# A change to a kernel

A Trainium2 kernel in Tile. Each change is traced through the code before it is run; then its result is given, and at the end why.

## The inputs

From the reference program:

~~~python
D_MODEL = 1024
BATCH = 1
SEQ = 256
DEPTH = 2
DEC_BATCH = 8
DEC_SEQ = 1
PAST_LEN = 256
PAGE_SIZE = 128
N_A_LAYERS = DEPTH // 2
N_B_LAYERS = DEPTH - N_A_LAYERS
S5_GROUP = 16
S5_GROUPS = D_MODEL // S5_GROUP
S5_STATE = 64
DT_MIN = 1e-3
DT_MAX = 1e-1
D_FF = 4 * D_MODEL
HEAD_DIM = 64
N_Q_HEADS = D_MODEL // HEAD_DIM
N_KV_HEADS = 4
Q_PER_KV = N_Q_HEADS // N_KV_HEADS
N_BRANCH = 3
CMP_BLOCK = 32
SEL_BLOCK = 64
N_SEL = 16
WINDOW = 512
CMP_HIDDEN = 4 * HEAD_DIM
Q_BLOCK = 64
ROPE_THETA = 10000.0
RMS_EPS = 1e-6
FORCE_SCORE = 1e3
kernel_name = 's5_nsa_yoco_decoder_step'
~~~

The reference program's inputs, by name, type and shape:

~~~text
x_prompt: float32 [1, 256, 1024]
x_sample: float32 [8, 1, 1024]
cache_cmp_kv: float32 [20, 128, 2, 4, 64]
cache_slc_kv: float32 [20, 128, 2, 4, 64]
cache_win_kv: float32 [8, 256, 2, 4, 64]
state_s5: float32 [1, 8, 64, 64, 2]
page_table: int32 [8, 2]
norm_mix: float32 [2, 1024]
norm_mlp: float32 [2, 1024]
w_up: float32 [2, 1024, 4096]
w_down: float32 [2, 4096, 1024]
s5_a_re: float32 [1, 64, 64]
s5_a_im: float32 [1, 64, 64]
s5_log_dt: float32 [1, 64]
s5_b_re: float32 [1, 64, 64, 16]
s5_b_im: float32 [1, 64, 64, 16]
s5_c_re: float32 [1, 64, 16, 64]
s5_c_im: float32 [1, 64, 16, 64]
s5_d: float32 [1, 1024]
s5_w_glu: float32 [1, 1024, 2048]
kv_norm: float32 [1024]
w_kv: float32 [1024, 1536]
k_norm: float32 [3, 64]
cmp_pos: float32 [2, 32, 64]
cmp_w1: float32 [2, 2048, 256]
cmp_w2: float32 [2, 256, 64]
nsa_w_in: float32 [1, 1024, 1072]
q_norm: float32 [1, 64]
nsa_w_o: float32 [1, 1024, 1024]
~~~

## The kernel

This version passes the check below. Parts that the changes do not touch are left out, as marked.

~~~python
import math
from contextlib import ExitStack
import numpy as np
import concourse.bass as bass
import concourse.tile as tile
from concourse import mybir
from concourse.masks import make_identity
NEG = -1e30
def _rope_tab(pos):
    f = np.power(np.float32(10000.0), -np.arange(32, dtype=np.float32) / np.float32(32)).astype(np.float32)
    a = np.asarray(pos, np.float32)[:, None] * f[None]
    c, s = np.cos(a), np.sin(a)
    return np.concatenate([c, c], 1), np.concatenate([-s, s], 1)
def shape_constants():
    p = np.arange(128)
    d = {}
    d["mask4"] = (p[:, None] // 32 == np.arange(4)[None]) * 1.0
    d["tri"] = np.where(p[None, :] <= p[:, None], 0.0, NEG)
    d["bone"] = (p[:, None] // 64 == p[None, :] // 64) / 64.0
    rot = np.zeros((128, 128))
    for m in range(128):
        if m % 64 < 32:
# ... lines 23 to 30 left out
    d["cs256"] = np.stack([np.tile(c[0], 2), np.tile(np.abs(s[0]) * np.sign(s[0][63] if s[0][63] else 1), 2)], 1)
    d["cs256"][:, 1] = np.tile(np.concatenate([s[0][32:], s[0][32:]]), 2)
# ... lines 33 to 58 left out
def small_constants():
    p = np.arange(128)
    t = p % 64 // 16
    return np.concatenate([t[:, None] == t[None], p[:, None] == 16 * np.arange(4)[None],
                           p[:, None] % 16 == np.arange(16)[None],
                           (p // 16 % 2)[:, None] == np.arange(2)[None]], 1).astype(np.float32)
# ... lines 65 to 67 left out
AF = mybir.ActivationFunctionType
ALU = mybir.AluOpType
AX = mybir.AxisListType
PSUM = bass.MemoryType.PSUM
PI = math.pi
EPS = 1e-6
NT = 264
class Ctx:
    pass
def mult(eng, out, a, b):
    eng.tensor_tensor(out, a, b, ALU.mult)
EXPC = (0.4999999403953552, 0.16666419804096222, 0.04166772961616516, 0.008374846540391445, 0.0013859227765351534)
def exp_acc(nc, pool, out, x, shape):
    V = nc.vector
    t, k, r, q = (pool.tile(shape, F32, tag=f"ex{i}", name=f"ex{i}") for i in range(4))
    s2 = pool.tile(shape, I32, tag="ex4", name="ex4")
# ... lines 84 to 93 left out
def rsqrt_steps(nc, pool, out, v, shape, bufs=None):
    V = nc.vector
    y = pool.tile(shape, F32, tag="rs0", name="rs0", bufs=bufs)
    a = pool.tile(shape, F32, tag="rs1", name="rs1", bufs=bufs)
    s = pool.tile(shape, I32, tag="rs2", name="rs2", bufs=bufs)
# ... lines 99 to 109 left out
def rsqrt_bits(nc, pool, out, v, shape, bufs=None):
    for _ in rsqrt_steps(nc, pool, out, v, shape, bufs):
        pass
def together(a, b, nb=1):
    for _ in a:
        for _ in range(nb):
            next(b, None)
    for _ in b:
        pass
F = dict(n=2, o=7, q=4, r=5)
def s5_stage(K, filler):
    nc, A, O = K.nc, K.A, K.O
    ident, ps = K.ident, K.ps
    V, S, G = nc.vector, nc.scalar, nc.gpsimd
    p, sm, tp = K.s5p, K.s5s, K.s5t
    TT = V.tensor_tensor
    def e8(shape, name, dt=F32):
        return K.e8.tile(shape, dt, tag="e8", name=name)
    tl = sm.tile([128, 1], F32, name="tl")
    S.activation(tl, K.ones[:, 0:1], AF.Sin)
    al = sm.tile([128, 3, 32], F32, name="al")
    nc.sync.dma_start(al, A["s5_al"])
    K.ptab = sm.tile([1, 16], I32, name="ptab")
    nc.sync.dma_start(K.ptab, A["page_table"])
    Bl = p.tile([128, 2, 2, 16, 16], F32, name="Bl")
    gB = p.tile([128, 2, 16, 16], F32, name="gB")
    nc.scalar.dma_start(Bl, A["s5_b"])
    nc.scalar.dma_start(gB, A["s5_gain"])
    K.fs = fs = e8([128, 2336], "fs")
# ... lines 139 to 141 left out
    Cl = p.tile([128, 2, 2, 16, 16], F32, name="Cl")
    nc.scalar.dma_start(Cl, A["s5_c"])
    U = e8([128, 2, 8, 2, 73], "U")
# ... lines 145 to 153 left out
    Bb = p.tile([128, 2, 16, 32], F32, name="Bb")
    V.memset(Bb, 0.0)
    Fb = p.tile([128, 4, 2, 16, 32], F32, name="Fb")
    def zero(t, n):
        S.activation(t, K.ones[:, 0:1].to_broadcast([128, n]), AF.Copy, scale=0.0)
# ... lines 159 to 162 left out
    dt = sm.tile([128, 32], F32, name="dt")
    exp_acc(nc, sm, dt, al[:, 2], [128, 32])
    ad = sm.tile([128, 2, 32], F32, name="ad")
    TT(ad, al[:, 0:2], dt.unsqueeze(1).to_broadcast([128, 2, 32]), ALU.mult)
    ard, aid = ad[:, 0], ad[:, 1]
    kf = sm.tile([128, 32], F32, name="kf")
    MAGIC = 12582912.0
    V.tensor_scalar(kf, aid, 1.0 / (2 * PI), MAGIC, ALU.mult, ALU.add)
    V.tensor_scalar(kf, kf, MAGIC, None, ALU.subtract)
    rs = sm.tile([128, 2, 32], F32, name="rs")
# ... lines 173 to 179 left out
    PIF = 3.1415925
    V.tensor_scalar(r, r, PIF, -PIF, ALU.min, ALU.max)
    sc = sm.tile([128, 2, 32], F32, name="sc")
# ... lines 183 to 185 left out
    mag = sm.tile([128, 32], F32, name="mag")
    exp_acc(nc, sm, mag, ard, [128, 32])
    den = sm.tile([128, 32], F32, name="den")
    t0 = sm.tile([128, 32], F32, name="t0")
    t1 = sm.tile([128, 32], F32, name="t1")
    am1 = sm.tile([128, 32], F32, name="am1")
# ... lines 192 to 195 left out
    def table(n, name):
        return tuple(sm.tile([128, n, 2, 2, 16], F32, name=f"{name}{i}") for i in "xrq")
    def swapped(x):
        return x[:, :, :, ::-1]
    def as_mult(T, a, b, act=False):
        x, r_, q_ = (t[:, a:b].rearrange("p k h r s -> p (k h) r s") for t in T)
        n = 2 * (b - a)
        re = x[:, :, 0:1].to_broadcast([128, n, 2, 16])
        if act:
            S.activation(r_, re, AF.Copy)
            S.activation(q_[:, :, 0], x[:, :, 1], AF.Copy, scale=-1.0)
            S.activation(q_[:, :, 1], x[:, :, 1], AF.Copy)
        else:
            V.tensor_copy(r_, re)
            V.tensor_scalar(q_[:, :, 0], x[:, :, 1], -1.0, None, ALU.mult)
            V.tensor_copy(q_[:, :, 1], x[:, :, 1])
    def tmul(T, o, a, y, n):
        x, r_, q_ = T
        w = sm.tile([128, n, 2, 2, 16], F32, tag="tw", name="tw")
        TT(x[:, o:o + n], x[:, a:a + n], r_[:, y:y + 1].to_broadcast([128, n, 2, 2, 16]), ALU.mult)
        TT(w, swapped(x)[:, a:a + n], q_[:, y:y + 1].to_broadcast([128, n, 2, 2, 16]), ALU.mult)
        TT(x[:, o:o + n], x[:, o:o + n], w, ALU.add)
    PT = PX, PR, PQ = table(5, "p")
# ... lines 219 to 223 left out
    t2 = sm.tile([128, 32], F32, name="t2")
# ... lines 225 to 231 left out
    ZR = sm.tile([128, 2, 2, 16], F32, name="ZR")
    ZQ = sm.tile([128, 2, 2, 16], F32, name="ZQ")
# ... lines 234 to 246 left out
    CQ = sm.tile([128, 4, 2, 2, 16], F32, name="CQ")
# ... lines 248 to 252 left out
    def gain(h):
        TT(Bl[:, h], Bl[:, h], gB[:, h].unsqueeze(1).to_broadcast([128, 2, 16, 16]), ALU.mult)
    def big(shape):
        n = int(np.prod(shape[1:]))
        return tp.tile([128, 2048], F32, tag="big", name="big")[:, 0:n]
    def powers_in(h):
        E[h] = e8([128, 2, 16, 4, 16], f"E{h}")
        e3[h] = p.tile([128, 2, 16, 16], F32, tag="e3", name="e3")
# ... lines 261 to 272 left out
    def bbar_block(h):
        for b in range(2):
            hs = slice(64 * b, 64 * b + 64)
            S.activation(Bb[hs, :, :, 16 * b:16 * b + 16], e3[h][hs], AF.Copy)
    def transpose_in(h):
        ET[h] = e8([128, 8, 2, 128], f"ET{h}")
        ETf = ET[h].rearrange("p q r x -> p (q r) x")
        for i in range(0, 16, 4):
            pt = ps("tr")
            for j in range(4):
                q, ri = (i + j) // 2, (i + j) % 2
                nc.tensor.transpose(pt[:, 128 * j:128 * j + 128],
                                    E[h][:, ri, 2 * q:2 * q + 2].rearrange("p a t c -> p (a t c)"), ident)
            S.activation(ETf[:, i:i + 4], pt[:, 0:512].rearrange("p (n x) -> p n x", x=128), AF.Copy)
    St = K.e16.tile([128, 2, 32, 73], F32, tag="e16", name="St")
# ... lines 288 to 308 left out
    def powers_out(h):
        Fc[h] = e8([128, 4, 2, 16, 16], f"Fc{h}")
        sh = [128, 4, 2, 16, 16]
        kb = lambda x: x[:, 1:5, h].unsqueeze(4).to_broadcast(sh)
        TT(Fc[h], Cl[:, h].unsqueeze(1).to_broadcast(sh), kb(PR), ALU.mult)
        w = big(sh).rearrange("p (k r s c) -> p k r s c", k=4, r=2, c=16)
        TT(w, Cl[:, h, ::-1].unsqueeze(1).to_broadcast(sh), kb(PQ), ALU.mult)
        TT(Fc[h], Fc[h], w, ALU.add)
    def expand(h, a, n):
        for b in range(2):
            hs = slice(64 * b, 64 * b + 64)
            S.activation(Fb[hs, :, :, a:a + n, 16 * b:16 * b + 16].rearrange("p k r s c -> p (k r) s c"),
                         Fc[h][hs, :, :, a:a + n].rearrange("p k r s c -> p (k r) s c"), AF.Copy)
    Kb = [None, None]
    dgn = sm.tile([128, 8], F32, name="dgn")
    dsk = sm.tile([128, 8, 16], F32, name="dsk")
# ... lines 325 to 345 left out
    SX = sm.tile([128, 9, 3, 32], F32, name="sx")
    def scan_tables():
        hs2 = lambda t: t.rearrange("p (h s) -> p h s", h=2)
        V.tensor_copy(hs2(SX[:, 1, 1]), PX[:, 4, :, 0])
        V.tensor_copy(hs2(SX[:, 1, 2]), PQ[:, 4, :, 0])
        V.tensor_copy(hs2(SX[:, 1, 0]), PX[:, 4, :, 1])
        for o, n in ((2, 1), (3, 2), (5, 4)):
            x, y = SX[:, o:o + n, 1:3], o - 1
            w = sm.tile([128, 4, 2, 32], F32, tag="tw", name="sw")[:, 0:n]
            TT(x, SX[:, 1:1 + n, 1:3], SX[:, y:y + 1, 1:2].to_broadcast([128, n, 2, 32]), ALU.mult)
            TT(w, SX[:, 1:1 + n, 2:0:-1], SX[:, y:y + 1, 0:3:2].to_broadcast([128, n, 2, 32]), ALU.mult)
            TT(x, x, w, ALU.add)
            V.tensor_scalar(SX[:, o:o + n, 0], SX[:, o:o + n, 2], -1.0, None, ALU.mult)
    def step(dst, src, n, i):
        sh = [128, 2, 32, n]
        w = tp.tile([128, 2048], F32, tag="big", name="big")
        a, b_ = (w[:, 512 * i:512 * i + 512].rearrange("p (r s n) -> p r s n", r=2, n=8)[:, :, :, 0:n] for i in range(2))
        x, o = St[:, :, :, src:src + n], St[:, :, :, dst:dst + n]
        TT(a, x, SX[:, i, 1:2].to_broadcast([128, 2, 32]).unsqueeze(3).to_broadcast(sh), ALU.mult)
        TT(b_, x[:, ::-1], SX[:, i, 0:3:2].unsqueeze(3).to_broadcast(sh), ALU.mult)
        TT(o, o, a, ALU.add)
        TT(o, o, b_, ALU.add)
    def up():
        for i in range(1, 7):
            step(16 + 8 * i, 8 + 8 * i, 8, 1)
        step(9, 64, 7, 1)
    def carry():
        for s in range(1, 7):
            step(9 + s, 8 + s, 1, 8)
    def down(s0, n):
        sl = slice(s0, s0 + n)
        for r_ in (0, 1):
            for rev in (0, 1):
                w = big([128, n, 7, 7]).rearrange("p (s i x) -> p s i x", i=7, x=7)
                c = St[:, r_ ^ rev, sl, 9:16].unsqueeze(2).to_broadcast([128, n, 7, 7])
                m = SX[:, 1:8, 2 * r_ if rev else 1, sl].rearrange("p i s -> p s i").unsqueeze(3).to_broadcast([128, n, 7, 7])
                o = St[:, r_, sl, 16:72].rearrange("p s (i x) -> p s i x", x=8)[:, :, :, 1:8]
                TT(w, c, m, ALU.mult)
                TT(o, o, w, ALU.add)
    yh, yl = [None], [None]
    def conv(ft, py):
        for d in range(4):
            nc.tensor.matmul(py[:, 8 + 64 * d if d else 0:NT], Kb[ft // 4][:, ft % 4, d],
                             xh[:, ft, 8 if d else 0:NT - 64 * d], start=(d == 0), stop=False)
    def from_states(ft, py):
        for t in range(4):
            for ri in range(2):
                for qd in range(4):
                    sl = 4 * (ft % 4) + qd
                    c0 = 8 if t else 0
                    nc.tensor.matmul(py[32 * qd:32 * qd + 32, c0 + 64 * t:72 + 64 * t], Fb[:, t, ri, sl],
                                     St[:, ri, 16 * (ft // 4) + sl, c0:72], start=False, stop=(t == 3 and ri == 1))
        ge = tp.tile([128, NT], F32, tag="ge", name="ge", bufs=2)
        S.activation(ge, py[:, 0:NT], AF.Gelu_apprx_tanh)
        S.activation(yh[0][:, ft], ge, AF.Copy)
        return ge
# ... lines 402 to 405 left out
    vm = sm.tile([128, 73], F32, name="vm")
    V.tensor_reduce(vm, pm[:, 0:511].rearrange("p (k n) -> p n k", k=7), AX.X, ALU.add)
    V.tensor_scalar(vm, vm, 1.0 / 1024, EPS, ALU.mult, ALU.add)
    rB = sm.tile([128, 73], F32, name="rB")
    rsqrt_bits(nc, sm, rB, vm, [128, 73])
    def scaled(h):
        u = U[:, h].rearrange("p q b n -> p (q b) n")
        TT(u, u, rB.unsqueeze(1).to_broadcast([128, 16, 73]), ALU.mult)
# ... lines 414 to 422 left out
    rb = sm.tile([128, NT], F32, name="rb")
# ... lines 424 to 446 left out
    for ft in range(6):
# ... lines 448 to 450 left out
    for ft in (6, 7):
# ... lines 452 to 454 left out
    def rests(fts):
        for ft in fts:
            TT(yl[0][:, ft], ges[ft], yh[0][:, ft].bitcast(F32), ALU.subtract)
# ... lines 458 to 462 left out
        for ft in range(s0 // 4, (s0 + n) // 4):
# ... lines 464 to 472 left out
    def finals():
# ... lines 474 to 485 left out
        X = fs[:, 1536:1632].rearrange("p (k s) -> p k s", k=3)
# ... lines 487 to 491 left out
        V.tensor_scalar(fin[:, 1], fin[:, 1], -1.0, None, ALU.mult)
        nc.sync.dma_start(O["s5_prompt"], fs[:, 1888:1952])
        yield
    K.finals = finals()
    filler(1000)
    return yh[0], yl[0]
def wload(K, src):
    raw = K.wr.tile([128, 8, 128], F32, tag="raw", name="raw")
    K.nc.sync.dma_start(raw, src)
    return raw
def wsplit(K, raw, n=8, parts=None):
    nc = K.nc
    for c in range(0, n, 4):
        h = K.wh.tile([128, 4, 128], F32R, tag="wh", name="wh")
        l = K.wh.tile([128, 4, 128], F32R, tag="wl", name="wl")
        for cols, src in parts or [(slice(0, 128), raw)]:
            nc.scalar.activation(h[:, :, cols], src[:, c:c + 4], AF.Copy)
            nc.vector.tensor_tensor(l[:, :, cols], src[:, c:c + 4], h[:, :, cols].bitcast(F32), ALU.subtract)
        for k in range(4):
            yield c + k, h[:, k], l[:, k]
def mm3(nc, out, wh, wl, xh, xl, start, stop):
    nc.tensor.matmul(out, wh, xh, start=start, stop=False)
    nc.tensor.matmul(out, wh, xl, start=False, stop=False)
    nc.tensor.matmul(out, wl, xh, start=False, stop=stop)
def split_x(K, src, h, l, g=None):
    nc = K.nc
    if g is None:
        nc.scalar.activation(h, src, AF.Copy)
        nc.vector.tensor_tensor(l, src, h.bitcast(F32), ALU.subtract)
    else:
        nc.scalar.activation(h, src, AF.Copy, scale=g)
        nc.vector.scalar_tensor_tensor(l, src, g, h.bitcast(F32), ALU.mult, ALU.subtract)
class Norm:
    def __init__(self, K):
        self.K = K
        self.acc = K.act.tile([128, NT], F32, tag="nacc", name="nacc")
        self.n = 0
    def add(self, x):
        nc, K = self.K.nc, self.K
        if self.n == 0:
            nc.scalar.activation(self.acc, x, AF.Square)
        else:
            sq = K.tmp.tile([128, NT], F32, tag="t", name="sq")
            nc.scalar.activation(sq, x, AF.Square)
            nc.gpsimd.tensor_tensor(self.acc, self.acc, sq, ALU.add)
        self.n += 1
    def meansq(self):
        nc, K = self.K.nc, self.K
        pt = K.ps("tr")
        nc.tensor.matmul(pt[:, 0:NT], K.ones, self.acc, start=True, stop=True)
        v = K.act.tile([128, NT], F32, tag="nv", name="nv")
        nc.vector.tensor_scalar(v, pt[:, 0:NT], 1.0 / 1024, EPS, ALU.mult, ALU.add)
        return v
def glu(K, gh, gl, xp, x, on_tile):
    nc = K.nc
    wv = K.A["s5_w_glu"]
    for m in range(8):
        pts = []
        for i in (1, 0):
            raw = wload(K, wv[i, m])
            pt = K.ps("mm")
            pts.append(pt)
            for k, h, l in wsplit(K, raw):
                mm3(nc, pt[:, 0:NT], h, l, gh[:, k], gl[:, k], k == 0, k == 7)
            if i == 1:
                sg = K.tmp.tile([128, NT], F32, tag="t", name="sg")
                nc.scalar.activation(sg, pt[:, 0:NT], AF.Sigmoid)
        z = K.tmp.tile([128, NT], F32, tag="t", name="z")
# ... lines 560 to 565 left out
def mlp(K, layer, xh, xl, norm, x, on_tile, side):
    nc = K.nc
    wu, wd = K.A["w_up"][layer], K.A["w_down"][layer]
    hh = [K.hid.tile([128, 8, NT], F32R, tag=f"hh{i}", name=f"hh{i}") for i in range(4)]
    hl = [K.hid.tile([128, 8, NT], F32R, tag=f"hl{i}", name=f"hl{i}") for i in range(4)]
    for m in range(32):
        raw = wload(K, wu[m])
        pt = K.ps("mm")
        for k, h, l in wsplit(K, raw):
            mm3(nc, pt[:, 0:NT], h, l, xh[:, k], xl[:, k], k == 0, k == 7)
        r = K.tmp.tile([128, NT], F32, tag="t", name="r")
        nc.scalar.activation(r, pt[:, 0:NT], AF.Relu)
        a = K.tmp.tile([128, NT], F32, tag="t", name="a")
        nc.vector.tensor_tensor(a, r, r, ALU.mult)
        split_x(K, a, hh[m // 8][:, m % 8], hl[m // 8][:, m % 8])
        if m == 0:
            r2 = norm.meansq()
            nc.vector.reciprocal(r2, r2)
        side(m)
    for m in range(8):
        pt = K.ps("mm")
        for q in range(4):
            raw = wload(K, wd[m, q])
            for k, h, l in wsplit(K, raw):
                mm3(nc, pt[:, 0:NT], h, l, hh[q][:, k], hl[q][:, k],
                    q + k == 0, q == 3 and k == 7)
        z = K.tmp.tile([128, NT], F32, tag="t", name="z")
# ... lines 593 to 595 left out
NP = 'm'
PDP = ()
PDA = ()
CPA = (0,)
PO = 'po'
NEG = -1e30
NPOOL = 20
def e8(K, shape, name, dt=F32):
    return K.e8.tile(shape, dt, tag="e8", name=name)
def comp_loads(K):
    nc = K.nc
    c = K.cp
    K.w2 = c.tile([128, 4, 64], F32, name="w2")
    nc.sync.dma_start(K.w2, K.A["cmp_w2"].rearrange("(x p) e -> p x e", p=128))
    K.gk = c.tile([128, 4, 64], F32, name="gk")
    nc.sync.dma_start(K.gk.rearrange("p a d -> p (a d)"), K.A["gains"].broadcast_to((128, 256)))
def comp_setup(K):
    nc = K.nc
    c = K.cp
    nc.gpsimd.tensor_scalar(K.gk[:, 3], K.gk[:, 3], 0.125, None, ALU.mult)
    K.ccT = c.tile([128, 2, 64], F32, name="ccT")
    rope_tables(K, K.ccT[:, 0], K.ccT[:, 1], K.cst("ccC"), K.cst("ccS"), 0)
    K.bias = c.tile([128, 4], F32, name="cbias")
    K.vcs = c.tile([128, 2, 64], F32, name="vcs")
    K.kcT = c.tile([128, 2, 64], F32, name="kcT")
def rope_tables(K, T1, T2, c, s, gi):
    g = K.gk[:, gi]
    G = K.nc.gpsimd
    G.tensor_tensor(T1, c, g, ALU.mult)
    G.tensor_tensor(T2[:, 0:32], s[:, 0:32], g[:, 32:64], ALU.mult)
    G.tensor_tensor(T2[:, 32:64], s[:, 32:64], g[:, 0:32], ALU.mult)
def comp_norm(K, pool, out, src, n):
    nc, V = K.nc, K.nc.vector
    sq = pool.tile([n, 64], F32, tag="cn", name="csq", bufs=3)
    ss = pool.tile([n, 1], F32, tag="cs1", name="css", bufs=2)
    nc.scalar.activation(sq, src, AF.Square, accum_out=ss)
    V.tensor_scalar(ss, ss, 1.0 / 64, EPS, ALU.mult, ALU.add)
    ri = pool.tile([n, 1], F32, tag="cs1", name="cri", bufs=2)
    rsqrt_bits(nc, pool, ri, ss, [n, 1])
    y = pool.tile([n, 64], F32, tag="cn", name="cy", bufs=3)
    t = pool.tile([n, 64], F32, tag="cn", name="ct", bufs=3)
# ... lines 637 to 641 left out
def sample_compress(K):
    nc = K.nc
    S, V, G = nc.scalar, nc.vector, nc.gpsimd
    K.pages = [nc.sync.value_load(K.ptab[0:1, i:i + 1]) for i in range(16)]
    w1v = K.A["cmp_w1"]
    def load(s, hf):
        blk = K.fil.tile([128, 17, 8, 16], F32, tag="blk", name="blk", bufs=3)
        f = lambda t: t.rearrange("p l x -> p (l x)")
        for pg in range(16):
            nc.sync.dma_start(f(blk[:, pg]), K.A["cache_cmp"][s, hf, bass.ds(K.pages[pg], 1)].rearrange("o p x -> (o p) x"))
        nc.sync.dma_start(f(blk[:, 16]), K.A["cmp_pos"][s, hf])
        return blk
    def load_w(s, lc):
        w = K.wr.tile([128, 4, 256], F32, tag="raw", name="w1")
        nc.sync.dma_start(w, w1v[s][:, 4 * lc:4 * lc + 4])
        return w
    w = {(0, lc): load_w(0, lc) for lc in range(2)}
    blk = {(0, 0): load(0, 0)}
    yield
    blk[0, 1] = load(0, 1)
    for lc in (2, 3):
        w[0, lc] = load_w(0, lc)
    yield
    comp_loads(K)
    blk[1, 0] = load(1, 0)
    yield
    for s in range(2):
        pts = [K.ps("fl"), K.ps("fl")]
        for lc in range(4):
            for l in range(4):
                for hf in range(2):
                    ll = 4 * lc + l
                    nc.tensor.matmul(pts[hf][:, 0:272], w[s, lc][:, l, 128 * hf:128 * hf + 128], blk[s, lc // 2][:, :, ll % 8],
                                     start=(ll == 0), stop=(ll == 15))
                if l == 1:
                    yield
            if s == 0:
                w[1, lc] = load_w(1, lc)
            if s == 0 and lc == 1:
                blk[1, 1] = load(1, 1)
            yield
        if s == 0:
            comp_setup(K)
            K.chid = e8(K, [128, 2, 2, 256], "chid")
        for hf in range(2):
            bi = K.bias[:, 2 * s + hf:2 * s + hf + 1]
# ... lines 688 to 690 left out
def comp_tail(K):
    nc = K.nc
    for bh in range(2):
# ... lines 694 to 699 left out
        kc = K.ld.tile([128, 64], F32, tag="cn", name="kc", bufs=3)
# ... lines 701 to 707 left out
def sample_keys(K):
    nc = K.nc
    S, V, G = nc.scalar, nc.vector, nc.gpsimd
    yield from comp_tail(K)
    K.KTs = [e8(K, [128, 2, 2, 522], f"KTs{i}") for i in range(4)]
    for b in range(8):
        kt = K.KTs[b // 2][:, b % 2]
        G.tensor_copy(kt[:, :, 0:8], K.kcT[:, :, 8 * b:8 * b + 8])
        for pg in range(2):
            nc.sync.dma_start(kt[:, :, 8 + 128 * pg:136 + 128 * pg], K.A["slc_kT"][bass.ds(K.pages[2 * b + pg], 1)]
                              .rearrange("o p g t -> (o p) g t"))
        nc.sync.dma_start(kt[:, :, 265:521], K.A["win_kT"][b])
        yield
def attn_tables(K):
    nc = K.nc
    K.gvec = K.tb.tile([128, 4], F32, name="gvec")
    nc.scalar.dma_start(K.gvec, K.A["gain_cols"])
    nc.vector.tensor_scalar(K.gvec[:, 3:4], K.gvec[:, 3:4], 0.125, None, ALU.mult)
    K.triR = K.tb.tile([128, 128], F32R, name="triR")
    nc.vector.tensor_copy(K.triR, K.cst("tri"))
    K.identR = K.tb.tile([128, 128], F32R, name="identR")
    nc.vector.tensor_copy(K.identR, K.ident)
    K.T = {}
    for nm, gi in (("slc", 1), ("win", 2), ("q", 3)):
        t1, t2 = (K.tb.tile([128, 2, 64], F32, name=f"T{i}{nm}") for i in range(2))
# ... lines 733 to 735 left out
        K.T[nm] = (t1, t2)
def kv_setup(K):
    at = K.at
    K.sK = at.tile([128, 12, 8], F32, name="sK")
    K.KTp = at.tile([128, 2, 2, 256], F32, name="KTp")
    K.Vp = at.tile([128, 2, 2, 256], F32, name="Vp")
    K.vnew = at.tile([8, 2, 256], F32, name="vnew")
    K.Qbd = at.tile([128, 8, 2, 32], F32, name="Qbd")
    K.nc.gpsimd.memset(K.Qbd, 0.0)
    K.kv, K.done = {}, {}
def token_scales(K, norm):
    nc, V = K.nc, K.nc.vector
    at, ak = K.at, K.ak
# ... lines 749 to 753 left out
    vt = ak.tile([128, 3], F32, name="vt")
# ... lines 755 to 757 left out
    K.rt = at.tile([128, 3], F32, name="rt")
    rsqrt_bits(nc, ak, K.rt, vt, [128, 3])
    K.et = at.tile([128, 2], F32, name="et")
    V.tensor_scalar(K.et, vt[:, 0:2], EPS, None, ALU.mult)
    K.es = at.tile([128, 8], F32, name="es")
    V.tensor_scalar(K.es, vx[:, 0:8], EPS, None, ALU.mult)
    pr = K.ps("tr")
    for i, (n, o) in enumerate(((128, 8), (128, 136), (8, 0))):
        dg = ak.tile([128, 128], F32, tag="dg", name="dg", bufs=2)
        V.tensor_scalar(dg[0:n, 0:n], K.ident[0:n, 0:n], K.rt[0:n, i:i + 1], None, ALU.mult)
        nc.tensor.matmul(pr[:, o:o + n], K.ones[0:n], dg[0:n, 0:n], start=True, stop=True)
    K.rstd = at.tile([128, NT], F32, name="rstd")
    nc.scalar.activation(K.rstd, pr[:, 0:NT], AF.Copy)
def kv_dense(K, br, xh, xl, queue, side):
    nc = K.nc
    wv = K.A["w_kv"]
    kv = K.kv[br] = K.ak.tile([128, 4, NT], F32, tag="kv", name="kv", bufs=3)
    for j in range(4):
        raw = wload(K, wv[4 * br + j])
        pt = K.ps("mm")
        for k, h, l in wsplit(K, raw):
            mm3(nc, pt[:, 0:NT], h, l, xh[:, k], xl[:, k], k == 0, k == 7)
        nc.scalar.activation(kv[:, j], pt[:, 0:NT], AF.Copy)
        K.done[br] = j + 1
        if br > 0 and j == 1:
            queue.append(kv_post(K, br))
        side()
def kv_scale(K):
    kv = K.kv[0]
    K.nc.vector.tensor_tensor(kv, kv, K.rstd.unsqueeze(1).to_broadcast([128, 4, NT]), ALU.mult)
def token_major(K, tag, tiles):
    pt = K.ps(tag)
    for qt in range(2):
        for j in range(2):
            o = 256 * qt + 128 * j
            K.nc.tensor.transpose(pt[:, o:o + 128], tiles[:, j, 8 + 128 * qt:136 + 128 * qt], K.ident)
    return pt.rearrange("p (q x) -> p q x", q=2)
def feature_major(K, tag, out, src):
    pt = K.ps(tag)
    for j in range(2):
        for qt in range(2):
            o = 256 * j + 128 * qt
            K.nc.tensor.transpose(pt[:, o:o + 128], src[:, qt, 128 * j:128 * j + 128], K.ident)
    K.nc.scalar.activation(out, pt.rearrange("p (j t) -> p j t", j=2), AF.Copy)
def kv_post(K, br):
    nc = K.nc
    S, V, G = nc.scalar, nc.vector, nc.gpsimd
    kv, nm = K.kv[br], ("cmp", "slc", "win")[br]
    if br == 0:
        nc.sync.dma_start(K.O["cmp_kv"], kv)
        yield
        return
    tm = K.ak.tile([128, 2, 512], F32, tag="tmk", name="tm", bufs=2)
# ... lines 811 to 820 left out
    G.tensor_copy(K.Vp[:, :, br - 1], tm[:, :, 256:512])
    nc.sync.dma_start(K.O[f"{nm}_kv_prompt"].rearrange("(q p) x -> p q x", q=2), tm)
    yield
    ps8 = K.ps("tr")
# ... lines 825 to 828 left out
def norm_rope(K, out, src, T):
    nc = K.nc
    S, V, G = nc.scalar, nc.vector, nc.gpsimd
    aq = K.aq
    h4 = lambda t: t.rearrange("p q (h d) -> p q h d", d=64)
    ss = aq.tile([128, 2, 4], F32, tag="tss", name="ss", bufs=3)
    t = aq.tile([128, 2, 256], F32, tag="tsq", name="t", bufs=2)
# ... lines 836 to 844 left out
    ri = aq.tile([128, 2, 4], F32, tag="tri", name="ri", bufs=3)
    rsqrt_bits(nc, aq, ri, ss, [128, 2, 4], 3)
    (G if "m" in NP else V).tensor_tensor(h4(out), h4(out), ri.unsqueeze(3).to_broadcast([128, 2, 4, 64]), ALU.mult)
def prompt_blocks(K, kv, s):
    nc = K.nc
    for gp in range(2):
        for g2 in range(2):
            for l in range(2):
                src = kv[64 * g2:64 * g2 + 64, 2 * s + gp, 8:NT].rearrange("p (n t l) -> p l n t", n=8, l=2)[:, l]
                dst = K.blkP[64 * l:64 * l + 64, s].rearrange("p t (n g) -> p g n t", g=4)[:, 2 * gp + g2]
                if l == 0:
                    nc.scalar.activation(dst, src, AF.Copy)
                else:
                    nc.vector.tensor_copy(dst, src)
def compress_weights(K):
    w1v = K.A["cmp_w1"]
    K.w1p = [e8(K, [128, 2, 4, 256], f"w1p{i}") for i in range(2)]
    for lc in range(4):
        K.nc.sync.dma_start(K.w1p[lc // 2][:, lc % 2], w1v[0][:, 4 * lc:4 * lc + 4])
def prompt_compress(K):
    nc = K.nc
    S, V, G = nc.scalar, nc.vector, nc.gpsimd
    at, ak = K.at, K.ak
    w1v = K.A["cmp_w1"]
    hid = ak.tile([128, 2, 2, 32], F32, name="hidP")
    K.blkP = ak.tile([128, 2, 16, 32], F32, tag="QT", name="blkP", bufs=1)
    for s in range(2):
        prompt_blocks(K, K.kv[0], s)
        if s == 1:
            yield
        pt = K.ps(PO)
        for lc in range(4):
            if s == 0:
                w = K.w1p[lc // 2][:, lc % 2]
            else:
                w = K.wr.tile([128, 4, 256], F32, tag="raw", name="w1")
                nc.sync.dma_start(w, w1v[s][:, 4 * lc:4 * lc + 4])
            for l in range(4):
                nc.tensor.matmul(pt[32 * l:32 * l + 32, 0:256], K.blkP[:, s, 4 * lc + l], w[:, l],
                                 start=(lc == 0), stop=(lc == 3))
            yield
        part = ak.tile([128, 256], F32, tag="part", name="part", bufs=1)
        S.activation(part, pt[:, 0:256], AF.Copy)
        ph = K.ps(PO)
        for hf in range(2):
            nc.tensor.matmul(ph[:, 32 * hf:32 * hf + 32], part[:, 128 * hf:128 * hf + 128], K.cst("selq"),
                             start=True, stop=True)
            S.activation(hid[:, s, hf], ph[:, 32 * hf:32 * hf + 32], AF.Gelu_apprx_tanh,
                         bias=K.bias[:, 2 * s + hf:2 * s + hf + 1])
    yield
    pc = K.ps(PO)
    for s in range(2):
        for hf in range(2):
            nc.tensor.matmul(pc[0:32, 64 * s:64 * s + 64], hid[:, s, hf], K.w2[:, 2 * s + hf],
                             start=(hf == 0), stop=(hf == 1))
    vc = ak.tile([32, 64], F32, name="vcp")
    V.tensor_copy(vc, pc[0:32, 64:128])
    kc = ak.tile([32, 64], F32, tag="cn", name="kcp", bufs=3)
    comp_norm(K, ak, kc, pc[0:32, 0:64], 32)
    yield
    K.kcb = at.tile([128, 2, 16], F32, name="kcb")
    G.memset(K.kcb, 0.0)
    pk = K.ps("tr")
    nc.tensor.transpose(pk[0:64, 0:32], kc, K.ident[0:32, 0:32])
    for g in range(4):
        S.activation(K.kcb[64 * (g % 2):64 * (g % 2) + 64, g // 2, 8 * (g % 2):8 * (g % 2) + 8],
                     pk[0:64, 0:32].rearrange("d (x g) -> d g x", g=4)[:, g], AF.Copy)
    pr = K.ps("tr")
    for gp in range(2):
        nc.tensor.matmul(pr[0:64, 64 * gp:64 * gp + 64], K.cst("selrep")[0:32, 64 * gp:64 * gp + 64], vc,
                         start=True, stop=True)
    K.vcm = at.tile([64, 2, 8, 64], F32, name="vcm")
    for gp in range(2):
        V.tensor_tensor(K.vcm[:, gp], pr[0:64, 64 * gp:64 * gp + 64].unsqueeze(1).to_broadcast([64, 8, 64]),
                        K.cst("mcv")[0:64].unsqueeze(2).to_broadcast([64, 8, 64]), ALU.mult)
    yield
def gates(K, xh, xl):
    nc = K.nc
    S, V, G = nc.scalar, nc.vector, nc.gpsimd
    at, ak = K.at, K.ak
    raw = K.wr.tile([128, 8, 48], F32, tag="raw", name="wg")
    nc.sync.dma_start(raw, K.A["w_gate"])
    pt = K.ps("mm")
    for k, h, l in wsplit(K, raw, parts=[(slice(0, 48), raw)]):
        mm3(nc, pt[0:48, 0:NT], h[:, 0:48], l[:, 0:48], xh[:, k], xl[:, k], k == 0, k == 7)
    g = ak.tile([48, NT], F32, name="gT")
    V.tensor_tensor(g, pt[0:48, 0:NT], K.rstd[0:48], ALU.mult)
    S.activation(g, g, AF.Sigmoid)
    S.activation(ak.tile([1, 1], F32, name="tle"), g[0:1, 0:1], AF.Exp)
    K.gp = at.tile([128, 2, 16, 3], F32, name="gp")
# ... lines 935 to 938 left out
    K.gs = at.tile([128, 2, 3], F32, name="gs")
    pg = K.ps("tr")
    for bh in range(2):
        lt = ak.tile([48, 4, 32], F32, tag="pct", name="glt", bufs=1)
# ... lines 943 to 947 left out
def q_dense(K, xh, xl, gp, queue):
    nc = K.nc
    S, V, G = nc.scalar, nc.vector, nc.gpsimd
    wv = K.A["w_q"][gp]
    for rp in range(2):
        for r in range(2):
            raw = wload(K, wv[2 * rp + r])
            pt = K.ps("mm")
            for k, h, l in wsplit(K, raw):
                mm3(nc, pt[:, 0:NT], h, l, xh[:, k], xl[:, k], k == 0, k == 7)
            S.activation(K.qr[gp][:, 2 * rp + r], pt[:, 0:NT], AF.Copy)
            if r == 1:
                G.tensor_copy(K.sK[:, 4 + 4 * gp + 2 * rp:6 + 4 * gp + 2 * rp], K.qr[gp][:, 2 * rp:2 * rp + 2, 0:8])
                queue.append(q_post(K, gp, rp))
            yield
def q_post(K, gp, rp):
    tag = "mm" if gp else "tr"
    r = slice(2 * rp, 2 * rp + 2)
    y = K.aq.tile([128, 2, 256], F32, tag="qn", name="qn", bufs=2)
    norm_rope(K, y, token_major(K, tag, K.qr[gp][:, r]), K.T["q"])
    yield
    feature_major(K, tag, K.QT[:, 4 * gp + 2 * rp:4 * gp + 2 * rp + 2], y)
    yield
def prompt_attn(K, oh, ol, side):
    nc = K.nc
    S, V, G = nc.scalar, nc.vector, nc.gpsimd
    aa = K.aa
    pcts = {}
    def cmp_branch(gp):
        cS = aa.tile([128, 2, 8, 8], F32, tag="cS", name="cS", bufs=1)
# ... lines 978 to 986 left out
        m = aa.tile([128, 2, 8], F32, tag="cm", name="cm", bufs=2)
# ... lines 988 to 991 left out
        dn = aa.tile([128, 2, 8], F32, tag="cd", name="cd", bufs=2)
# ... lines 993 to 1003 left out
        pcts[gp] = aa.tile([64, 256], F32, tag="pct", name="pct", bufs=2)
# ... lines 1005 to 1024 left out
    def softmax(gp, rp, u, banks):
        n = 4 if u == 0 else 2
        L = 512 // n
        out = []
        for g2 in range(2):
            head = (2 * gp + g2) * 4 + 2 * rp + max(u - 1, 0)
            sv = banks[g2].rearrange("p (n k) -> p n k", n=n)
            nm = aa.tile([128, n], F32, tag="nm", name="nm", bufs=6)
            den = aa.tile([128, n], F32, tag="den", name="den", bufs=6)
            P = aa.tile([128, 522], F32, tag="P", name="P", bufs=4)[:, 0:512].rearrange("p (n k) -> p n k", n=n)
# ... lines 1035 to 1044 left out
            else:
                (G if (u > 0, g2) in PDP else V).tensor_tensor(P, P, den.unsqueeze(2).to_broadcast([128, n, L]), ALU.mult)
            out.append(P)
        return out
    def transposed(gp, rp, u, Ps, PTs):
# ... lines 1050 to 1064 left out
    def values(gp, r, PT):
        po = K.ps(PO)
        nc.tensor.matmul(po[:, 0:256], K.vcm[:, gp, 2 * r:2 * r + 2].rearrange("p a d -> p (a d)"), pcts[gp],
                         start=True, stop=False)
        for br in range(2):
            for kt in range(2):
                for g2 in range(2):
                    g = 2 * gp + g2
                    rhs = PT[:, g2, br, 0:256] if kt == 0 else PT[:, g2, br, 256:384]
                    nc.tensor.matmul(po[64 * g2:64 * g2 + 64, 128 * kt:256], K.Vp[:, kt, br, 64 * g:64 * g + 64], rhs,
                                     start=False, stop=(br == 1 and kt == 1))
        split_x(K, po[:, 0:256], oh[:, 4 * gp + r, 8:NT], ol[:, 4 * gp + r, 8:NT])
    units = [(gp, rp, u) for gp in range(2) for rp in range(2) for u in range(3)]
    sc, sm = {}, {}
    n = len(units)
    cmp_branch(0)
    for i in range(n + 2):
# ... lines 1082 to 1085 left out
        if i >= 2:
            gp, rp, u = units[i - 2]
            if u == 0:
                PTs = [aa.tile([128, 2, 2, 384], F32, tag="PT", name="PT", bufs=3) for _ in range(2)]
# ... lines 1090 to 1093 left out
def rsqrt_pool(nc, pool, out, v, shape):
    G = nc.gpsimd
    y = pool.tile(shape, F32, tag="rs0", name="rs0")
    a = pool.tile(shape, F32, tag="rs1", name="rs1")
    s = pool.tile(shape, I32, tag="rs2", name="rs2")
    nc.vector.tensor_scalar(s, v.bitcast(I32), 1, None, ALU.logical_shift_right)
    nc.vector.tensor_scalar(y.bitcast(I32), s, -1.0, float(0x5F3759DF), ALU.mult, ALU.add)
    for i in range(3):
        G.tensor_tensor(a, y, y, ALU.mult)
        G.tensor_tensor(a, a, v, ALU.mult)
        G.tensor_scalar(a, a, -0.5, 1.5, ALU.mult, ALU.add)
        G.tensor_tensor(out if i == 2 else y, a, y, ALU.mult)
def sample_qk(K):
    nc = K.nc
    S, V, G = nc.scalar, nc.vector, nc.gpsimd
    at, ak = K.at, K.aa
    f = lambda t: t.rearrange("p a b -> p (a b)")
    sq = ak.tile([128, 12, 8], F32, name="ssq")
# ... lines 1112 to 1114 left out
    v = ak.tile([128, 4, 8, 4], F32, tag="pe", name="sv", bufs=1).rearrange("p a b c -> p (a b c)")[:, 0:96]
    V.tensor_tensor(v.rearrange("p (a b) -> p a b", b=8), pt[:, 0:96].rearrange("p (a b) -> p a b", b=8),
                    K.es.unsqueeze(1).to_broadcast([128, 12, 8]), ALU.add)
    ri = ak.tile([128, 96], F32, name="sri")
# ... lines 1119 to 1127 left out
    sR = at.tile([128, 12, 8], F32, name="sR")
# ... lines 1129 to 1131 left out
    for i in range(4):
        for br in range(2):
            G.tensor_copy(K.KTs[i][:, :, :, 264 + 257 * br].rearrange("p b g -> p g b"),
                          sR[:, 2 * br:2 * br + 2, 2 * i:2 * i + 2])
    nc.sync.dma_start(K.O["new_k"], sR[:, 0:4])
    nc.sync.dma_start(K.O["new_v"], K.vnew)
    for gp in range(2):
        for g2 in range(2):
# ... lines 1140 to 1142 left out
def load_values(K, bh):
    nc = K.nc
    t = [e8(K, [128, 4, 2, 256], f"vr{bh}{br}") for br in range(bh == 0, 2)]
    if bh == 0:
        t = [K.vr0.rearrange("p k n -> p (k n)")[:, 0:2048].rearrange("p (b g x) -> p b g x", b=4, g=2)] + t
    for b4 in range(4):
        b = 4 * bh + b4
        for pg in range(2):
            nc.sync.dma_start(t[0][:, b4, pg], K.A["slc_v"][bass.ds(K.pages[2 * b + pg], 1)]
                              .rearrange("o t x -> (o t) x"))
        nc.sync.dma_start(t[1][:, b4], K.A["cache_win_kv"][b, :, 256:512].rearrange("(g t) x -> t g x", t=128))
    return t
def sample_attn(K, oh, ol):
    nc = K.nc
    S, V, G = nc.scalar, nc.vector, nc.gpsimd
    aa = K.aa
    os = aa.tile([128, 8, 8], F32, name="os")
    vr = {0: load_values(K, 0)}
    for bh in range(2):
# ... lines 1162 to 1171 left out
        P = aa.tile([128, 522], F32, tag="sP", name="sP", bufs=1)
        m = aa.tile([128, 3], F32, tag="sm", name="sm", bufs=2)
        den = aa.tile([128, 3], F32, tag="sden", name="sden", bufs=2)
# ... lines 1175 to 1184 left out
        pe = aa.tile([128, 4, 8, 4], F32, tag="pe", name="pe", bufs=1)
# ... lines 1186 to 1188 left out
        pn = aa.tile([128, 2, 8], F32, tag="pn", name="pn", bufs=1)
# ... lines 1190 to 1195 left out
        pts = [K.tmp.tile([128, NT], F32, tag="t", name="pts") for _ in range(2)]
# ... lines 1197 to 1203 left out
        ptx = aa.tile([128, 3, 128], F32, tag="ptx", name="ptx", bufs=1)
# ... lines 1205 to 1217 left out
        t = K.tmp.tile([128, NT], F32, tag="t", name="so")[:, 0:256].rearrange("p (g d) -> p g d", g=4)
        V.tensor_tensor(t, po[:, 0:256].rearrange("p (g d) -> p g d", g=4),
                        K.cst("maskg").unsqueeze(2).to_broadcast([128, 4, 64]), ALU.mult)
        o = aa.tile([128, 64], F32, tag="so2", name="so2", bufs=1)
# ... lines 1222 to 1231 left out
        yield
    split_x(K, os, oh[:, :, 0:8], ol[:, :, 0:8])
def out_proj(K, oh, ol, x, split, on_tile):
    nc = K.nc
    wv = K.A["nsa_w_o"]
    def part(m, gps):
        n = 4 * len(gps)
        raw = K.wr.tile([128, n, 128], F32, tag="raw", name="raw")
        nc.sync.dma_start(raw, wv[m][:, 4 * gps[0]:4 * gps[0] + n])
        pt = K.ps("mm")
        for k, h, l in wsplit(K, raw, n):
            kk = 4 * gps[0] + k
            mm3(nc, pt[:, 0:NT], h, l, oh[:, kk], ol[:, kk], k == 0, k == n - 1)
        nc.vector.tensor_tensor(x[:, m], x[:, m], pt[:, 0:NT], ALU.add)
        if gps[-1] == 1:
            on_tile(m)
# ... lines 1248 to 1251 left out
def one(f, *a):
    f(*a)
    yield
def build(ctx, tc, A, O):
    nc = tc.nc
    K = Ctx()
    K.nc, K.tc, K.A, K.O = nc, tc, A, O
    _, off = shape_constants()
    cp = K.cp = ctx.enter_context(tc.tile_pool(name="cp", bufs=1))
    phase = ExitStack()
    pools = {}
    def psum(ctx, name, bufs):
        pool = ctx.enter_context(tc.tile_pool(name=name, bufs=1, space=PSUM))
        for tag in bufs:
            pools[tag] = pool, bufs[tag], tag
    K.ps = lambda tag: pools[tag][0].tile([128, 512], F32, tag=pools[tag][2], name="ps_" + tag, bufs=pools[tag][1])
# ... lines 1268 to 1270 left out
    ctile = cp.tile([128, wid], F32, name="cst")
    K.cst = lambda n: ctile[:, off[n][0]:off[n][1]]
    K.ident, K.mask4 = cp.tile([128, 128], F32, name="ident"), K.cst("mask4")
    make_identity(nc, K.ident)
    K.ones = cp.tile([128, 128], F32, name="ones")
    nc.vector.memset(K.ones, 1.0)
    K.vec = cp.tile([128, 198], F32, name="vec")
    K.e8 = ctx.enter_context(tc.tile_pool(name="e8", bufs=E8N))
    K.e16 = ctx.enter_context(tc.tile_pool(name="e16", bufs=1))
    def pair(a, b, dt):
        t = K.e16.tile([128, 2, 2336], dt, tag="e16", name=a + b)
        return [t[:, i, 0:2112].rearrange("p (k n) -> p k n", n=NT) for i in range(2)]
    K.wr = ctx.enter_context(tc.tile_pool(name="wr", bufs=4))
    K.load_cst = lambda: nc.sync.dma_start(ctile, A["cst"])
    ft = lambda dt, name: e8(K, [128, 8, NT], name, dt)
    K.wh = ctx.enter_context(tc.tile_pool(name="wh", bufs=4))
    with ExitStack() as es:
        K.fil = es.enter_context(tc.tile_pool(name="fil", bufs=1))
        K.s5p = es.enter_context(tc.tile_pool(name="s5", bufs=1))
        K.s5s = es.enter_context(tc.tile_pool(name="s5s", bufs=1))
        K.s5t = es.enter_context(tc.tile_pool(name="s5t", bufs=1))
        es.enter_context(tc.manual_schedule())
        steps = sample_compress(K)
        def filler(n):
            for _ in range(n):
                next(steps, None)
        gh, gl = s5_stage(K, filler)
    K.act = ctx.enter_context(tc.tile_pool(name="act", bufs=1))
    K.tmp = ctx.enter_context(tc.tile_pool(name="tmp", bufs=6))
    K.tb = ctx.enter_context(tc.tile_pool(name="tb", bufs=1))
    x = ft(F32, "x")
    xh, xl = pair("xh", "xl", F32R)
    n1 = Norm(K)
    def on1(m):
        split_x(K, x[:, m], xh[:, m], xl[:, m], K.vec[:, 16 + m:17 + m])
        n1.add(x[:, m])
        if m > 0:
            with after(nc.vector):
                next(K.finals, None)
    def after(eng):
        return tc.issue_after([i for i in nc.cur_bb.bb.instructions if i.engine == eng.engine][-1])
    with tc.issue_after(K.last_scan):
        glu(K, gh, gl, K.xp, x, on1)
    with ExitStack() as es:
        K.hid = es.enter_context(tc.tile_pool(name="hid", bufs=1))
        kh, kl = pair("kh", "kl", F32R)
        n2 = Norm(K)
        def on2(m):
            split_x(K, x[:, m], kh[:, m], kl[:, m], K.vec[:, 32 + m:33 + m])
            n2.add(x[:, m])
            if m == 1:
                compress_weights(K)
            with after(nc.sync):
                nc.sync.dma_start(O["win_old"][m], A["cache_win_kv"][m, 1:256])
        K.ld = es.enter_context(tc.tile_pool(name="ld", bufs=2))
        keys = sample_keys(K)
        def side(m):
            if m < 4 or m % 2 == 0:
                next(keys, None)
            if m == 10:
                with after(nc.gpsimd), after(nc.vector):
                    attn_tables(K)
# ... lines 1333 to 1336 left out
    with ExitStack() as es:
        K.at = es.enter_context(tc.tile_pool(name="at", bufs=1))
        K.aq = es.enter_context(tc.tile_pool(name="aq", bufs=1))
        K.QT = K.at.tile([128, 8, 256], F32, name="QT")
        with ExitStack() as ek:
            K.ak = ek.enter_context(tc.tile_pool(name="ak", bufs=1))
            kv_setup(K)
            queue, comp, qs = [], [], []
            def steps_of(plan):
                it = iter(plan)
                def step():
                    while queue and next(queue[0], "end") == "end":
                        queue.pop(0)
                    for c in next(it, ""):
                        next((comp if c == "c" else qs)[0], None)
                return step
            def split_q():
                K.qh, K.ql = ft(F32R, "qh"), ft(F32R, "ql")
                for m in range(8):
                    split_x(K, x[:, m], K.qh[:, m], K.ql[:, m], K.vec[:, 8 + m:9 + m])
                    yield
            qs.append(split_q())
            def step_0():
                if not K.kv.get("scales"):
                    K.kv["scales"] = True
                    token_scales(K, n2)
            kv_dense(K, 0, kh, kl, queue, step_0)
            kv_scale(K)
            queue.append(kv_post(K, 0))
            comp.append(prompt_compress(K))
            step = steps_of(PLAN)
            kv_dense(K, 1, kh, kl, queue, step)
            K.qr = {0: K.ak.tile([128, 4, NT], F32, tag="kv", name="qr0", bufs=3)}
            def do_kv2():
                kv_dense(K, 2, kh, kl, queue, step)
            def do_q0():
                for _ in q_dense(K, K.qh, K.ql, 0, queue):
                    step()
            for f in (do_kv2, do_q0) if KVQ else (do_q0, do_kv2):
                f()
            gates(K, K.qh, K.ql)
            step()
            qr1, K.vr0 = pair("qr1", "vr0", F32)
            K.qr[1] = qr1[:, 0:4]
            queue1 = []
            q1 = q_dense(K, K.qh, K.ql, 1, queue1)
            for i in range(Q1):
                next(q1)
                step()
            while queue:
                step()
            for _ in comp[0]:
                pass
        oh, ol = ft(F32R, "oh"), ft(F32R, "ol")
        with ExitStack() as ek:
            K.aa = ek.enter_context(tc.tile_pool(name="aa", bufs=1))
            steps = {"s": one(sample_qk, K), "a": sample_attn(K, oh, ol)}
            def side(i, cmp_branch):
                steps.setdefault("d", one(cmp_branch, 1))
                for c in SIDE.get(i, ""):
                    if c == "q":
                        with after(nc.tensor):
                            next(q1, None)
                    else:
                        next(steps[c] if c in steps else queue1[int(c)], None)
            prompt_attn(K, oh, ol, side)
            for _ in q1:
                pass
            for g in queue1 + [steps[c] for c in "dsa"]:
                for _ in g:
                    pass
        yh, yl = ft(F32R, "yh"), ft(F32R, "yl")
        n3 = Norm(K)
        def on3(m):
            split_x(K, x[:, m], yh[:, m], yl[:, m], K.vec[:, 24 + m:25 + m])
            n3.add(x[:, m])
        out_proj(K, oh, ol, x, SPLIT, on3)
    with ExitStack() as es:
        K.hid = es.enter_context(tc.tile_pool(name="hid", bufs=1))
        def on4(m):
            nc.sync.dma_start(O["y"][m], x[:, m])
        mlp(K, 1, yh, yl, n3, x, on4, lambda m: None)
E8N = 7
PSC = dict(fl=2, tr=3)
PSA = dict(mm=3)
PSB = dict(sc=2,po=1)
SIDE = {0: "0", 1: "q0", 2: "1s", 3: "1", 4: "ad", 5: "aa", 6: "aa", 7: "aa", 8: "aa", 9: "aa", 10: "a"}
Q1 = 3
KVQ = 0
PLAN = ('cccc', 'qqq', 'qqq', 'qq', '', 'c', 'c', 'c', 'c', 'c', '', 'c', 'c', 'c', 'c', 'c')
SPLIT = 3
_OUTS = (("y", (8, 128, 264)), ("cmp_kv", (128, 4, 264)), ("slc_kv_prompt", (256, 512)), ("win_kv_prompt", (256, 512)),
         ("win_old", (8, 255, 512)), ("new_k", (128, 4, 8)), ("new_v", (8, 2, 256)),
         ("s5_prompt", (128, 64)), ("s5_sample", (128, 512)))
def tiles(w, k=8):
    K_, M = w.shape
    return w.reshape(K_ // (128 * k), k, 128, M // 128, 128).transpose(3, 0, 2, 1, 4)
def inputs_of(x):
# ... lines 1435 to 1454 left out
    return dict(
# ... lines 1456 to 1471 left out
        cmp_pos=np.repeat(pos[..., None], 16, -1).reshape(2, 2, 128, 128),
        cmp_w1=x["cmp_w1"].reshape(2, 16, 128, 256).transpose(0, 2, 1, 3),
        cmp_w2=x["cmp_w2"].reshape(512, 64), cst=shape_constants()[0])
def outputs_of(r):
# ... lines 1476 to 1487 left out
def kernel(**inputs):
# ... lines 1489 to 1492 left out
    ins, A, O = {}, {}, {}
    for n, a in arr.items():
        a = np.ascontiguousarray(a)
        ins[n + "_in"] = a
        A[n] = nc.dram_tensor(n + "_in", a.shape, mybir.dt.from_np(a.dtype), kind="ExternalInput").ap()
    for n, s in _OUTS:
        O[n] = nc.dram_tensor(n + "_out", s, F32, kind="ExternalOutput").ap()
# ... lines 1500 to 1505 left out
~~~

## The check

Each version is built for the chip and then run in the instruction-level simulator with its race detector on. The run must end, and the outputs must be finite and agree with the reference within bounds. A version can fail by a data race, a semaphore race, a deadlock, NaN or inf, wrong values, a read of memory that it has not written, or a refusal by the build. The simulator fills memory that was never written with NaN and refuses most reads of bytes that still belong to an earlier tile. Tile gives a tile its slot at its first write; tiles of one tag take their slots in the order in which the code first writes them, while other ready work may be reordered; a deadlock over slots is found when the kernel is built. The race detector takes semaphore waits and drains, with what follows from them, as order. Queue order serves between TensorE's matmuls and transposes, except in the row-tile case below; on another engine it does not order a compute instruction's write after an earlier compute instruction's read, whatever the distance. It also counts as data races, when nothing orders them, two engines on one PSUM bank and 32-partition quadrant, reads included; two matmuls from different row tiles of one tiling mode into one bank and quadrant; and two Pool instructions in which different Q7 cores both read or both write the same 16 partitions, the cores being counted from each operand's start partition. A wait on an engine's compute instruction covers its earlier compute instructions. Most reads of SBUF or PSUM bytes last written under another tensor's name are refused, padding included.

## Change 1, to the kernel above

~~~diff
--- before.py
+++ after.py
@@ -1315,9 +1315,11 @@
         K.hid = es.enter_context(tc.tile_pool(name="hid", bufs=1))
         kh, kl = pair("kh", "kl", F32R)
         n2 = Norm(K)
+        K.qh, K.ql = ft(F32R, "qh"), ft(F32R, "ql")
         def on2(m):
             split_x(K, x[:, m], kh[:, m], kl[:, m], K.vec[:, 32 + m:33 + m])
             n2.add(x[:, m])
+            split_x(K, x[:, m], K.qh[:, m], K.ql[:, m], K.vec[:, 8 + m:9 + m])
             if m == 1:
                 compress_weights(K)
             with after(nc.sync):
@@ -1341,21 +1343,15 @@
         with ExitStack() as ek:
             K.ak = ek.enter_context(tc.tile_pool(name="ak", bufs=1))
             kv_setup(K)
-            queue, comp, qs = [], [], []
+            queue, comp = [], []
             def steps_of(plan):
                 it = iter(plan)
                 def step():
                     while queue and next(queue[0], "end") == "end":
                         queue.pop(0)
-                    for c in next(it, ""):
-                        next((comp if c == "c" else qs)[0], None)
+                    for _ in range(next(it, 0)):
+                        next(comp[0], None)
                 return step
-            def split_q():
-                K.qh, K.ql = ft(F32R, "qh"), ft(F32R, "ql")
-                for m in range(8):
-                    split_x(K, x[:, m], K.qh[:, m], K.ql[:, m], K.vec[:, 8 + m:9 + m])
-                    yield
-            qs.append(split_q())
             def step_0():
                 if not K.kv.get("scales"):
                     K.kv["scales"] = True
@@ -1423,7 +1419,7 @@
 SIDE = {0: "0", 1: "q0", 2: "1s", 3: "1", 4: "ad", 5: "aa", 6: "aa", 7: "aa", 8: "aa", 9: "aa", 10: "a"}
 Q1 = 3
 KVQ = 0
-PLAN = ('cccc', 'qqq', 'qqq', 'qq', '', 'c', 'c', 'c', 'c', 'c', '', 'c', 'c', 'c', 'c', 'c')
+PLAN = (4, 0, 0, 0, 0, 1, 1, 1, 1, 1, 0, 1, 1, 1, 1, 1)
 SPLIT = 3
 _OUTS = (("y", (8, 128, 264)), ("cmp_kv", (128, 4, 264)), ("slc_kv_prompt", (256, 512)), ("win_kv_prompt", (256, 512)),
          ("win_old", (8, 255, 512)), ("new_k", (128, 4, 8)), ("new_v", (8, 2, 256)),
~~~

### Trace

1. Hunks in order.
 - (a) `K.qh, K.ql = ft(F32R, "qh"), ft(F32R, "ql")` moves up before `on2`: two tiles of tag `e8` in pool `K.e8`.
 - (b) `on2(m)` gains a `split_x` of `x[:, m]` into `K.qh[:, m]`, `K.ql[:, m]` with gain column `8 + m`, placed before `compress_weights` at m == 1.
 - (c) `split_q`, `qs` and the "q" branch of `step` go; `step` now advances `comp[0]` by a count.
 - (d) `PLAN` becomes 16 integers.
 No PSUM tag, hand-written semaphore or shape is altered.

2. Operands of (b). `split_x` with `g` issues a ScalarE copy with a `[128, 1]` scale and a VectorE `scalar_tensor_tensor`. Source `x` is F32 in SBUF, outputs are F32R in SBUF, and all start at partition 0. `K.vec[:, 8 + m:9 + m]` runs over columns 8 to 15 of 198. The removed generator made the same call on the same columns, and `kh` takes columns 32 to 39 in the same function. Legal, and one quadrant throughout.

3. Data of (b). Is `x[:, m]` final when it is split? `on2` already splits that column into `kh` and squares it in `n2.add`. The tail of `mlp` before `on_tile` is partly left out (lines 593 to 595), but the added call sits right after the others and reads the same bytes. Later, `out_proj` adds to `x` only after attention, so the early read takes the same value as the old one. Values are unaffected.

4. Plan of (d). Old characters per entry: 'cccc' is 4 c, then three q entries and an empty one, five single c, an empty one, five single c. New: 4, 0, 0, 0, 0, 1×5, 0, 1×5. The c counts match entry by entry. At the first `step`, `comp` already holds `prompt_compress(K)`. `next(it, 0)` yields an int for `range`. Closed.

5. Slots of tag `e8`: `K.e8 = ... tile_pool(name="e8", bufs=E8N)` with `E8N = 7`. Which tiles are live around `on2`?
 - `x`: 1, written in `glu`, read until `out_proj`, the second `mlp` and `O["y"]`.
 - `K.KTs` 0 to 3: 4, made in `sample_keys`, which `side(m)` advances; `sample_qk` writes them again with `G.tensor_copy(K.KTs[i]...)`.
 - `w1p0`, `w1p1`: 2, made in `compress_weights` at `on2(1)`, read by `prompt_compress` for s == 0.
 - `qh`, `ql`: 2, now first written in `on2(0)`, read by `gates` and both `q_dense` calls.
 The sum is 9, against 7 slots.

6. How did the previous order fit? First writes ran `x`, the four KTs, `w1p0`, `w1p1`: seven. The first `step` ran 'cccc', which issues all s == 0 matmuls; these release both `w1p` tiles. Only then did 'qqq' write `qh` and `ql` into the freed slots. The removed generator carried that order.

7. New order of first writes. `on2(0)` writes `qh`, then `ql`. `on2(1)` calls `split_x` and then `compress_weights`, whose first DMA is the first write of `w1p0`. Tiles of one tag take slots in code order, so `w1p0` and `w1p1` come after `qh` and `ql`. Once `x`, the four KTs, `qh` and `ql` hold 7 slots, `w1p0` must wait for a release. The last KTs writes could conceivably fall after `on2(1)`, as `comp_tail` and lines 1333 to 1336 are partly left out. Then either `w1p` or the KTs would be short of slots. With `side` called 18 times effectively (m = 0 to 3, then 4, 6, ..., 30) and eight iterations plus the yields of `comp_tail`, the KTs very probably precede `on2`.

8. Can any of the seven be released while `w1p0` waits? `x` cannot. `qh` and `ql` are released only after the last matmul of `q_dense(..., 1, ...)`. The KTs are written by `sample_qk` from `sR`, which its left-out middle lines compute from the whole of `K.sK`; `q_dense` 1 copies its output into `K.sK`, so these copies into the KTs wait for it. So the question becomes: can `q_dense` for gp = 1 run without `w1p`? Its data inputs are `qh`, `ql` and raw weights, with no reference to `w1p`. A scheduler free to reorder might pass it ahead, so shared slots must be checked.

9. Tag "raw" in `K.wr` has `bufs=4`. In `prompt_compress` the s == 1 pass loads `w = K.wr.tile(..., tag="raw")` four times. Run `step`:
 - `kv_dense` 1: entry 0 gives 4 (s == 0, lc 0 to 3), then 0, 0, 0.
 - `q_dense` 0 (as `KVQ = 0`): 0, then 1 (tail of s == 0, `prompt_blocks` for s == 1, yield), 1 (raw for lc 0), 1 (lc 1).
 - `kv_dense` 2: 1 (lc 2), 1 (lc 3), 0, 1.
 After `j == 1` of `kv_dense` 2 all four s == 1 tiles stand in the raw order.

10. When does one of those four raws release? Its matmuls write the s == 1 `pt = K.ps(PO)`, with `PO = 'po'` and `PSB = dict(sc=2,po=1)`: one slot. That slot is held first by the s == 0 `pt`, whose matmuls read `K.w1p[lc // 2]`, then by `ph`, which needs `part` from that `pt`. With `w1p0` unwritten, the s == 0 `pt` never finishes, so the s == 1 `pt` never gets its slot, and none of the four raw tiles is released.

11. The cycle. The four raw slots are held by s == 1 `w` tiles. The next raw, that of `kv_dense` 2 with j = 2, waits, and so do the raws of `gates` and `q_dense` 1, all later in the tag's order. Then `q_dense` 1 never runs; `qh` and `ql` are never released; `w1p0` never gets a slot; the s == 0 matmuls never run; the raws never release. Reordering other ready work does not help, since the order within each tag is fixed. Even the one `q1` step left for `prompt_attn` lies after `for _ in comp[0]: pass`.

12. Other places. No tile is resized and none is added, so space is unchanged. `gates` reads `qh`, `ql` under the same names. No finding there.

13. Forecast. The value and legality questions closed. What remains is nine tiles needing to be live over seven `e8` slots, with `w1p` behind `qh` and `ql` and their release behind raw slots that wait on `w1p`. It does not depend on timing. Deadlock over slots is found when the kernel is built, so it comes before any run.

Verdict before the run: it deadlocks (chance of passing: 3 in 100).

### Result

The version deadlocked.

~~~text
DeadlockException: Deadlock detected!
Tile qr1vr0_5687 (needed by I-6185, InstDMACopy from kernel.py::1151) is waiting for a slot of tag 'e16' of pool 'e16' (bufs=1); all of that tag's slots are held by khkl_2034.
Tile w1p0_3802 (needed by I-3804, InstDMACopy from kernel.py::863) is waiting for a slot of tag 'e8' of pool 'e8' (bufs=7); all of that tag's slots are held by KTs0_2253, KTs1_2254, KTs2_2255, KTs3_2256, qh_2036, ql_2037, x_1370.
Tile raw_5502 (needed by I-5503, InstDMACopy from kernel.py::500) is waiting for a slot of tag 'raw' (without tag= or offset=, a tile's tag is its name) of pool 'wr' (bufs=4); all of that tag's slots are held by w1_5297, w1_5372, w1_5421, w1_5496.
If the tiles on a line above must be live at the same time, raise bufs= for their tag or give some of them another tag.
  line 1496, in kernel: with tile.TileContext(nc, schedule_with_timeline_sim=True) as tc:
~~~

## Trying a fix

Steps 5 to 11 found it: `w1p0_3802` waits at `bufs=7` behind `qh_2036` and `ql_2037`, while the four `w1` tiles fill `raw`. `qr1vr0_5687` waits downstream. Taking the s == 0 weights from `raw`, as s == 1 does, leaves seven `e8` tiles and adds no space.

~~~diff
--- before.py
+++ after.py
@@ -857,9 +857,4 @@
                 else:
                     nc.vector.tensor_copy(dst, src)
-def compress_weights(K):
-    w1v = K.A["cmp_w1"]
-    K.w1p = [e8(K, [128, 2, 4, 256], f"w1p{i}") for i in range(2)]
-    for lc in range(4):
-        K.nc.sync.dma_start(K.w1p[lc // 2][:, lc % 2], w1v[0][:, 4 * lc:4 * lc + 4])
 def prompt_compress(K):
     nc = K.nc
@@ -875,9 +870,6 @@
         pt = K.ps(PO)
         for lc in range(4):
-            if s == 0:
-                w = K.w1p[lc // 2][:, lc % 2]
-            else:
-                w = K.wr.tile([128, 4, 256], F32, tag="raw", name="w1")
-                nc.sync.dma_start(w, w1v[s][:, 4 * lc:4 * lc + 4])
+            w = K.wr.tile([128, 4, 256], F32, tag="raw", name="w1")
+            nc.sync.dma_start(w, w1v[s][:, 4 * lc:4 * lc + 4])
             for l in range(4):
                 nc.tensor.matmul(pt[32 * l:32 * l + 32, 0:256], K.blkP[:, s, 4 * lc + l], w[:, l],
@@ -1321,6 +1313,4 @@
             n2.add(x[:, m])
             split_x(K, x[:, m], K.qh[:, m], K.ql[:, m], K.vec[:, 8 + m:9 + m])
-            if m == 1:
-                compress_weights(K)
             with after(nc.sync):
                 nc.sync.dma_start(O["win_old"][m], A["cache_win_kv"][m, 1:256])
~~~

With `w1p` gone, `x`, four KTs, `qh` and `ql` make exactly seven. The s == 0 loads enter `raw` after the first raw of `kv_dense` 1; their matmuls need only `blkP` and the free `po` slot, so they release without `qh` or `ql`. Each load is 4 KiB per partition, the size of a raw tile. The new risk is a second cycle through `raw` or left-out lines, but the s == 1 loads already follow this pattern. Chance of passing: 88 in 100.

The patched version passed the check.

The run confirms that the build finds an order for the slots and that the simulator's outputs agree with the reference; the patched version was not run on a chip. The patch cures the fault: the seven long-lived `e8` tiles no longer need a release. It keeps the early split and gives up fetching the s == 0 weights during the first `mlp`. `E8N = 9` is another place, at 18688 more bytes per partition, if they fit; it was not run.

## Why change 1 failed

The deciding rule is that tiles of one tag get their slots in the order in which the code first writes them, which the check states: reordering cannot let a later tile of the tag pass a waiting one. Before the change, `PLAN` began with 'cccc', so the reads of the preloaded weights stood in the code before 'qqq' first wrote `qh` and `ql`, and their slots could be released.

On a chip. The build stops while the instructions are being ordered, so no program exists and nothing reaches a chip.

The trace in hindsight. Step 7 decided it, with steps 10 and 11 closing the cycle. Its counts hold: with `Q1 = 3` of four yields, `SIDE`'s one "q", at 1, runs the fourth and last projection, ahead of "s" at 2; and m below 4 gives 4 advances of `keys` and even m from 4 to 30 gives 14, so 18 out of 32 calls of `side`. The message settles the KTs doubt, which rested on left-out lines; it also names `qr1vr0`, which the trace missed.

To carry over. When a long-lived tile's first write moves earlier in a shared tag, list the tag's live tiles at that point against `bufs`, and check whether releasing any of them depends on a tile that now queues behind it.
